# A change to a kernel

A Trainium2 kernel in raw Bass for eight cores. Each change is traced through the code before it is run; then its result is given, and at the end why.

## The inputs

From the reference program:

~~~python
D_MODEL = 1024
BATCH = 8
SEQ = 2048
DEPTH = 2
N_A_LAYERS = DEPTH // 2
N_B_LAYERS = DEPTH - N_A_LAYERS
HEAD_DIM = 64
RWKV_HEADS = D_MODEL // HEAD_DIM
DECAY_LORA = 64
AAA_LORA = 64
GATE_LORA = 160
ATTN_HEADS = D_MODEL // HEAD_DIM
KV_HEADS = 4
GROUP = ATTN_HEADS // KV_HEADS
WINDOW = 128
BLOCK = 128
D_FF = 2816
CONV_WIDTH = 3
RMS_EPS = 1e-6
GN_EPS = 64e-5
NEG_INF = -1e30
def setup_inputs(seed: int = 0) -> dict:
    key = jax.random.key(seed)
    ks = jax.random.split(key, 27)
    nrm = lambda k, shape, scale: jax.random.normal(k, shape, jnp.float32) * scale
    D, NA, NB = D_MODEL, N_A_LAYERS, N_B_LAYERS
    return {
        'x': nrm(ks[0], (BATCH, SEQ, D), 1.0),
        'norm_g': 1.0 + nrm(ks[1], (DEPTH, 4, D), 0.05),
        'mu': jax.random.uniform(ks[2], (NA, 6, D), jnp.float32),
        'w_rkv': nrm(ks[3], (NA, 3, D, D), D ** -0.5),
        'w_decay0': jax.random.uniform(ks[4], (NA, D), jnp.float32, -6.5, -1.5),
        'w_decay1': nrm(ks[5], (NA, D, DECAY_LORA), D ** -0.5),
        'w_decay2': nrm(ks[6], (NA, DECAY_LORA, D), 0.1 * DECAY_LORA ** -0.5),
        'a0': nrm(ks[7], (NA, D), 0.1),
        'a1': nrm(ks[8], (NA, D, AAA_LORA), D ** -0.5),
        'a2': nrm(ks[9], (NA, AAA_LORA, D), 0.5 * AAA_LORA ** -0.5),
        'g1': nrm(ks[10], (NA, D, GATE_LORA), D ** -0.5),
        'g2': nrm(ks[11], (NA, GATE_LORA, D), GATE_LORA ** -0.5),
        'k_k': 0.85 + nrm(ks[12], (NA, D), 0.05),
        'k_a': 1.0 + nrm(ks[13], (NA, D), 0.05),
        'r_k': nrm(ks[14], (NA, RWKV_HEADS, HEAD_DIM), 0.1),
        'gn_g': 1.0 + nrm(ks[15], (NA, D), 0.05),
        'gn_b': nrm(ks[16], (NA, D), 0.01),
        'w_o_rwkv': nrm(ks[17], (NA, D, D), D ** -0.5),
        'kv_g': 1.0 + nrm(ks[18], (D,), 0.05),
        'w_kv': nrm(ks[19], (D, 2 * KV_HEADS * HEAD_DIM), D ** -0.5),
        'w_q': nrm(ks[20], (NB, D, ATTN_HEADS * HEAD_DIM), D ** -0.5),
        'sinks': nrm(ks[21], (NB, ATTN_HEADS), 0.5),
        'w_o_attn': nrm(ks[22], (NB, ATTN_HEADS * HEAD_DIM, D), (ATTN_HEADS * HEAD_DIM) ** -0.5),
        'w_up': nrm(ks[23], (DEPTH, D, 2 * D_FF), D ** -0.5),
        'conv_w': nrm(ks[24], (DEPTH, CONV_WIDTH, 2 * D_FF), CONV_WIDTH ** -0.5),
        'conv_b': nrm(ks[25], (DEPTH, 2 * D_FF), 0.01),
        'w_down': nrm(ks[26], (DEPTH, D_FF, D), D_FF ** -0.5),
    }
~~~

## The kernel

This version passes the check below. Parts that the changes do not touch are left out, as marked.

~~~python
import numpy as np
import concourse.bass as bass
import concourse.mybir as mybir
from contextlib import ExitStack
from concourse.bass_utils import run_bass_kernel_spmd
F32 = mybir.dt.float32
BF16 = mybir.dt.bfloat16
AF = mybir.ActivationFunctionType
ALU = mybir.AluOpType
AX = mybir.AxisListType
T, D, DFF = 2048, 1024, 2816
NCST = 1352
NPAR = 544
C0 = float(np.exp(-0.5))
OFF_X = 0
OFF_H = 65536
OFF_Z = 98432
# ... lines 18 to 23 stand in the diff
        self.e = None
    def wait_ge(self, sem, val):
        if self.done.get(id(sem), 0) < val:
            self.done[id(sem)] = val
            self.e.wait_ge(sem, val)
class KB:
    def __init__(self, nc, es, dram):
# ... lines 31 to 40 left out
        self.hT = self.bf(OFF_H, 8 * 2049).rearrange("p (c t) -> p c t", c=8)
# ... lines 42 to 49 left out
    def sem(self, name):
        if name not in self.sems:
            self.sems[name] = self.nc.alloc_semaphore(name)
        return self.sems[name]
# ... lines 54 to 56 left out
    def f32(self, off, n):
        assert off % 4 == 0 and off + 4 * n <= ASZ, (off, n)
        return self.arena[:, off // 4: off // 4 + n]
# ... lines 60 to 71 left out
    def bank(self, b, lo=0, hi=512):
        return self.pp[b // 2][:, (b % 2) * 512 + lo: (b % 2) * 512 + hi]
    def bankb(self, b, lo=0, hi=1024):
        v = self.pp[b // 2][:, (b % 2) * 512: (b % 2) * 512 + 512].bitcast(BF16)
        return v[:, lo:hi]
# ... lines 77 to 110 left out
    for tg in range(4):
        free(tg)
        e.dma_start(out=k.xT[:, tg, :, :], in_=k.d["x"][tg, :, :, :]).then_inc(d_x[tg], 16)
def rwkv(k):
    d, hT = k.d, k.hT
    k.zT = hT
    k.wreset(OFF_X)
    A = lambda n, dt: k.walloc(n, dt, OFF_H)
# ... lines 119 to 149 left out
    ab = [A(1024, BF16).rearrange("p (n t) -> p n t", n=8) for _ in range(4)]
    out_at = k.wtop
    mix = [A(8 * 512, BF16).rearrange("p (k t) -> p k t", k=8) for _ in range(3)]
# ... lines 153 to 158 stand in the diff
    gq = A(6 * 512, BF16).rearrange("p (g t) -> p g t", g=6)
    Bz = A(6 * 512, F32).rearrange("p (g t) -> p g t", g=6)
    th = A(1024, F32)
# ... lines 162 to 194 left out
    NU = 32
    SLOTS = range(-1, NU + 2)
    AB = k.pp[0]
    BC, BD, BE = k.bank(2), k.bank(3), k.bank(4)
    d_wr = [k.sem("d_wr0"), k.sem("d_wr1")]
    d_cst, v_set, d_x, d_lw, d_l2 = k.sem("d_cst"), k.sem("v_set"), [k.sem("d_x%d" % i) for i in range(4)], k.sem("d_lw"), k.sem("d_l2")
    a_nsq, p_ns, a_nl, a_nr, v_h, g_h0, g_lw, g_xx = (
        k.sem(n) for n in ("a_nsq", "p_ns", "a_nl", "a_nr", "v_h", "g_h0", "g_lw", "g_xx"))
    p_lo, a_lo, v_xx, v_mix = (k.sem(n) for n in ("p_lo", "a_lo", "v_xx", "v_mix"))
    p_wa, a_th, a_t1, v_sc, a_ex, g_pc = (k.sem(n) for n in ("p_wa", "a_th", "a_t1", "v_sc", "a_ex", "g_pc"))
    p_k, a_kk, p_n8, v_d8, v_rd8, p_d, v_m, v_k2 = (k.sem(n) for n in ("p_k", "a_kk", "p_n8", "v_d8", "v_rd8", "p_d", "v_m", "v_k2"))
    g_A, g_kka, g_kb, v_bt, g_kt, p_r, v_r, v_rkr = (k.sem(n) for n in ("g_A", "g_kka", "g_kb", "v_bt", "g_kt", "p_r", "v_r", "v_rkr"))
    p_v, a_v, p_g, a_g, p_bo, v_bv, v_B = (k.sem(n) for n in ("p_v", "a_v", "p_g", "a_g", "p_bo", "v_bv", "v_B"))
    p_vt, a_vt, p_bk, a_bk = (k.sem(n) for n in ("p_vt", "a_vt", "p_bk", "a_bk"))
    p_ab, v_ab, p_mn, v_mn, p_ak, v_ak, g_T0, p_X, a_X, p_T, v_T = (
# ... lines 210 to 215 stand in the diff
    def sp(e, w):
        e.dma_start(out=k.cst[:], in_=d["cst"][:, :]).then_inc(d_cst, 16)
        e.dma_start(out=k.par[:, 0:NPAR], in_=d["par"][:, :]).then_inc(d_cst, 16)
        load_x(k, e, w, d_x, lambda tg: None)
    def pe(e, w):
# ... lines 221 to 224 left out
        def hidden(tg, v):
# ... lines 226 to 229 left out
            w.wait_ge(a_vt, v)
            w.wait_ge(v_bv, v)
            w.wait_ge(a_bk, v)
            for bk, lo, hi in ((5, 0, 128), (6, 128, 256), (7, 256, 288)):
                out = k.bank(bk)[0:hi - lo, :]
                for kk in range(8):
                    e.matmul(out, la[:, kk, lo:hi], hT[:, kk, cur], start=kk == 0, stop=False)
                for kk in range(8):
                    ins = e.matmul(out, lb[:, kk, lo:hi], hT[:, kk, prev], start=False, stop=kk == 7)
                ins.then_inc(p_lo, 1)
        def logits(v):
            tg, c = v // 8, v % 8
            cf = slice(c * 128, (c + 1) * 128)
            w.wait_ge(a_vt, v)
            w.wait_ge(a_lo, 3 * tg + 3)
            w.wait_ge(v_bv, v)
            e.matmul(k.bank(5), wd2a2[0:64, cf], wa[tg % 2][0:64, :], start=True, stop=True)
            e.matmul(k.bank(6), wd2a2[64:128, cf], wa[tg % 2][64:128, :], start=True, stop=True).then_inc(p_wa, 1)
        def key(v, part):
            w.wait_ge(v_mix, 8 * (v // 8) + 8)
            w.wait_ge(d_wr[v % 2], 16 * (v // 2 + 1))
            w.wait_ge(a_bk, v)
# ... lines 252 to 296 left out
        def key_tokens(v):
            w.wait_ge(v_B, v + 1)
            w.wait_ge(v_bt, v + 1)
            w.wait_ge(g_kt, v + 1)
# ... lines 301 to 321 left out
        def matrices_k(u):
            w.wait_ge(g_kt, u + 1)
# ... lines 324 to 354 left out
        def step_w(s):
            q = s // 8
            if s % 8 == 0:
                w.wait_ge(v_ak, 2 * q + 2)
                w.wait_ge(a_vt, 2 * q + 2)
                w.wait_ge(a_bk, 2 * q + 2)
                w.wait_ge(v_T, 5 * (2 * q + 2))
                w.wait_ge(g_S0, 2)
            w.wait_ge(v_Sb, s)
            for j, u, n, c in units_of(s):
                for h in range(2):
                    out = BD[hs[h], j * 64:(j + 1) * 64]
                    e.matmul(out, ak[u % 4][hs[h], n, 0:64], tok[u % 5][hs[h], 0, n, :], start=True, stop=False)
                    ins = e.matmul(out, ar[u % 5][hs[h], n, 0, :], Sb[n % 2][hs[h], c, :], start=False, stop=True)
            ins.then_inc(p_W, 1)
        def step_u(s):
            w.wait_ge(a_W, s + 1)
            for j, u, n, c in units_of(s):
                for h in range(2):
                    ins = e.matmul(BD[hs[h], 128 + j * 64:128 + (j + 1) * 64], Tf[u % 4][hs[h], n, :], Wb[hs[h], j, :], start=True, stop=True)
            ins.then_inc(p_U, 1)
        def step_s(s):
            w.wait_ge(a_U, s + 1)
            for j, u, n, c in units_of(s):
                for h in range(2):
                    out = BD[hs[h], 256 + j * 64:256 + (j + 1) * 64]
                    e.matmul(out, tok[u % 5][hs[h], 1, n, :], Ub[hs[h], j, :], start=True, stop=False)
                    ins = e.matmul(out, tok[u % 5][hs[h], 2, n, :], tok[u % 5][hs[h], 0, n, :], start=False, stop=True)
            ins.then_inc(p_S, 1)
        def step_y(s):
            w.wait_ge(a_U, s + 1)
            w.wait_ge(v_t, s // 4)
            for j, u, n, c in units_of(s):
                for h in range(2):
                    out = BE[hs[h], j * 256 + (n % 4) * 64:j * 256 + (n % 4 + 1) * 64]
                    e.matmul(out, Sb[n % 2][hs[h], c, :], ar[u % 5][hs[h], n, 1, :], start=True, stop=False)
                    e.matmul(out, Ub[hs[h], j, :], ab[u % 4][hs[h], n, 64:128], start=False, stop=False)
                    ins = e.matmul(out, tok[u % 5][hs[h], 0, n, :], ak[u % 4][hs[h], n, 64:128], start=False, stop=True)
            ins.then_inc(p_Y, 1)
        def variance(m):
            w.wait_ge(a_y, m + 1)
            for tb in range(4):
                ins = e.matmul(k.bank(4, 2 * tb, 2 * tb + 2), ysq[:, tb * 128:(tb + 1) * 128], hsel, start=True, stop=True)
            ins.then_inc(p_var, 1)
# ... lines 399 to 404 stand in the diff
            for c in range(8):
                w.wait_ge(a_nsq, 8 * tg + c + 1)
                ins = e.matmul(k.bank(tg % 2), k.onesb, nsq[tg % 2][:, c, :], start=c == 0, stop=c == 7)
            ins.then_inc(p_ns, 1)
# ... lines 409 to 415 stand in the diff
            if b: matrices_b(u)
            if u >= 3: variance(u - 3)
            if a: key(v, 0)
            if ch: step_w(s)
# ... lines 420 to 425 left out
            if ch: step_u(s)
            if a: key_norm(v)
            if ch: step_s(s)
            if b: power(u, 1)
            if u >= 3: output_scale(u - 3)
            if a: receptance(v, 2)
            if ch: step_w(s + 1)
# ... lines 433 to 436 left out
            if ch: step_u(s + 1)
            if ch: step_y(s)
# ... lines 439 to 441 left out
            if ch: step_s(s + 1)
            if b: power(u, 4)
            if ch: step_w(s + 2)
            if ch: step_y(s + 1)
            if ch: step_u(s + 2)
# ... lines 447 to 451 left out
            if ch: step_s(s + 2)
            if b: inverse(u, 5)
            if a: value(v, 3)
            if ch: step_y(s + 2)
            if a: bonus(v)
            if ch: step_w(s + 3)
            if ch: step_u(s + 3)
            if a: value_tokens(v)
            if b: inverse(u, 6)
            if a: key_tokens(v)
# ... lines 462 to 469 stand in the diff
            w.wait_ge(p_g, 8 * (tg - 1))
            w.wait_ge(p_lo, 3 * tg + 1)
            e.activation(wa[tg % 2][0:64, :], k.bank(5)[0:64, :], AF.Tanh)
            e.activation(wa[tg % 2][64:128, :], k.bank(5)[64:128, :], AF.Copy).then_inc(a_lo, 1)
# ... lines 474 to 494 left out
        def decays(v):
            w.wait_ge(v_sc, v + 1)
            w.wait_ge(g_kt, v)
            w.wait_ge(g_kb, v)
            w.wait_ge(g_A, v)
            w.wait_ge(v_r, v)
            w.wait_ge(g_pc, v)
            e.activation(t3[:, :, 1:65], eight(cum), AF.Exp, scale=-0.5 * C0)
            e.activation(t2, cum, AF.Exp, bias=mln2, scale=0.5 * C0).then_inc(a_ex, 1)
        def value(v):
            w.wait_ge(p_v, v + 1)
            w.wait_ge(p_vt, v - 1)
            w.wait_ge(v_bv, v - 1)
            e.activation(vfm[v % 2], k.bank(5), AF.Copy).then_inc(a_v, 1)
        def gate(v):
            g = v // 2
            w.wait_ge(p_g, v + 1)
            w.wait_ge(g_z, 2 * (g - 3) + 2)
            e.activation(gq[:, (g % 3) * 2 + v % 2, :], k.bank(7), AF.Identity, scale=gng8(v % 8)).then_inc(a_g, 1)
        def value_tokens(v):
            w.wait_ge(p_vt, v + 1)
            w.wait_ge(p_Y, chain_done((v - 5) // 2))
            e.activation(tok[v % 5][:, 0], eight(k.bank(5)), AF.Copy).then_inc(a_vt, 1)
        def key_tokens(v):
            w.wait_ge(p_bk, v + 1)
            e.activation(tok[v % 5][:, 1:3], k.bankb(7).rearrange("p (x n i) -> p x n i", x=2, n=8), AF.Copy).then_inc(a_bk, 1)
        def powers(u, s):
            w.wait_ge(p_X, 5 * u + s)
            w.wait_ge(p_T, 5 * u + max(s - 2, 0))
            if s < 5:
                e.activation(XX[s % 2].rearrange("p x n s -> p (x n s)"), AB[:, :], AF.Copy).then_inc(a_X, 1)
            else:
                e.activation(XX[s % 2][:, 1], eight(AB[:, 512:1024]), AF.Copy).then_inc(a_X, 1)
        def step_w(s):
            w.wait_ge(p_W, s + 1)
            e.activation(Wb.rearrange("p c i -> p (c i)"), BD[:, 0:128], AF.Copy, scale=-1.0).then_inc(a_W, 1)
        def step_u(s):
            w.wait_ge(p_U, s + 1)
            w.wait_ge(p_Y, s)
            e.activation(Ub.rearrange("p c i -> p (c i)"), BD[:, 128:256], AF.Copy).then_inc(a_U, 1)
        def output(m):
            w.wait_ge(p_Y, 4 * m + 4)
            w.wait_ge(p_var, m)
# ... lines 538 to 543 stand in the diff
            e.activation(nsq[tg % 2][:, c, :], X(tg, c), AF.Square).then_inc(a_nsq, 1)
        def norm_rstd(tg):
            w.wait_ge(d_cst, 32)
            w.wait_ge(p_ns, tg + 1)
# ... lines 548 to 551 left out
        for tg in range(4):
# ... lines 553 to 557 left out
        for u in SLOTS:
            v, b, a, ch = u + 1, 0 <= u < NU, u + 1 < NU, u >= 2
            s = 4 * (u - 2)
            if a: rates(v)
# ... lines 562 to 567 stand in the diff
            if b: powers(u, 2)
            if ch: step_u(s + 1)
            if b: powers(u, 3)
            if ch: step_w(s + 2)
# ... lines 572 to 577 stand in the diff
            if ch: step_u(s + 3)
            if a: value_tokens(v)
# ... lines 580 to 585 stand in the diff
            w.wait_ge(p_v, 8 * tg)
            w.wait_ge(g_kb, 8 * tg)
            w.wait_ge(g_kt, 8 * tg)
            w.wait_ge(v_bt, 8 * tg)
            w.wait_ge(v_rkr, 8 * tg)
            def delta(kk):
                e.tensor_tensor(xx[kk % 2], hT[:, kk, prev], hT[:, kk, cur], ALU.subtract).then_inc(v_xx, 1)
# ... lines 593 to 595 left out
            for kk in range(8):
# ... lines 597 to 603 left out
                for i, mu in enumerate((0, 2, 3)):
                    ins = e.scalar_tensor_tensor(mix[i][:, kk, :], xx[kk % 2], k.pcol(8 + mu, kk), hT[:, kk, cur], ALU.mult, ALU.add)
# ... lines 606 to 613 left out
        def key(v):
# ... lines 615 to 617 left out
            w.wait_ge(g_kt, v)
# ... lines 619 to 631 left out
        def key_scale(v):
            w.wait_ge(p_d, v + 1)
            w.wait_ge(g_kb, v + 1)
# ... lines 635 to 644 left out
        def bonus(v):
# ... lines 646 to 649 left out
            e.tensor_tensor(rmb, k.bank(6), vfm[v % 2], ALU.mult).then_inc(v_bv, 1)
            w.wait_ge(v_bv, v + 1)
            w.wait_ge(a_g, v + 1)
            w.wait_ge(g_z, 2 * (g - 3) + 2)
# ... lines 654 to 672 left out
        def step_s(s):
            q, n = s // 8, s % 8
            c = (2 * q) % 8
            w.wait_ge(p_S, s + 1)
            w.wait_ge(g_Sf, s)
            w.wait_ge(v_Sb, s)
            e.tensor_tensor(St, BD[:, 256:384].rearrange("p (c i) -> p c i", c=2), Sf[:, c:c + 2, :], ALU.add).then_inc(v_St, 1)
            w.wait_ge(v_St, s + 1)
            w.wait_ge(p_Y, s)
            w.wait_ge(g_pc, 2 * q + 2)
            e.tensor_tensor(Sb[(n + 1) % 2][:, c:c + 2, :], St, pcs[:, q % 3, :, n:n + 1].to_broadcast([128, 2, 64]), ALU.mult).then_inc(v_Sb, 1)
        def variance(m):
            w.wait_ge(p_var, m + 1)
            w.wait_ge(g_rs, 3 * m)
            e.tensor_scalar(e8, k.bank(4, 0, 8), eps64, None, ALU.add).then_inc(v_e8, 1)
        def normalise(m):
# ... lines 689 to 694 stand in the diff
            e.tensor_scalar(k.par[:, NPAR:NPAR + 48], k.par[:, 64:112], -1.0, 1.0, ALU.mult, ALU.add)
            e.tensor_scalar(k.par[:, NPAR + 48:NPAR + 64], k.par[:, 112:128], 0.5, None, ALU.mult)
            e.tensor_scalar(k.par[:, NPAR + 64:NPAR + 72], k.par[:, 136:144], -2.0, 2.0, ALU.mult, ALU.add)
# ... lines 698 to 700 left out
        def normed(tg, c):
            w.wait_ge(a_nr, tg + 1)
            e.scalar_tensor_tensor(hT[:, c, 1 + tg * 512: 1 + (tg + 1) * 512], X(tg, c), k.pcol(0, c), nr[tg % 2],
                                   ALU.mult, ALU.mult).then_inc(v_h, 1)
        constants()
        for tg in range(4):
# ... lines 707 to 709 left out
        for u in SLOTS:
            v, b, a, ch = u + 1, 0 <= u < NU, u + 1 < NU, u >= 2
            s = 4 * (u - 2)
            if b: matrices_b(u)
            if u >= 3: variance(u - 3)
# ... lines 715 to 717 left out
            if ch: step_s(s)
            if u >= 3: normalise(u - 3)
            if a: key_norm(v)
# ... lines 721 to 726 stand in the diff
            if ch: step_s(s + 2)
            if b: factor(u, 5)
            if a: bonus(v)
# ... lines 730 to 737 stand in the diff
            e.dma_start(out=wr[v % 2].rearrange("p i k f -> p (i k f)"), in_=d["w_rkv"][v % 8, :, :]).then_inc(d_wr[v % 2], 16)
        def out_weights():
            w.wait_ge(p_k, NU)
            w.wait_ge(p_r, NU)
            w.wait_ge(p_v, NU)
            e.dma_start(out=w_out, in_=d["w_o_rwkv"][:, :, :]).then_inc(d_wo, 16)
# ... lines 744 to 747 left out
        def chunk_decay(v):
# ... lines 749 to 752 left out
            e.tensor_copy(pcs[:, g % 3, v % 2, :], t3[:, :, 64]).then_inc(g_pc, 1)
        def products(v):
# ... lines 755 to 764 left out
            e.tensor_tensor(kt[v % 2], k2, t2, ALU.mult).then_inc(g_kt, 1)
            w.wait_ge(g_kka, v + 1)
            e.tensor_tensor(kkn, kkn, t2, ALU.mult).then_inc(g_kb, 1)
        def variance(m):
            w.wait_ge(v_e8, m + 1)
            w.wait_ge(g_rs, 3 * m)
            e.tensor_tensor(rs8, e8, mhalf, ALU.pow).then_inc(g_rs, 1)
            w.wait_ge(g_rs, 3 * m + 1)
            w.wait_ge(p_rs, m)
            e.tensor_copy(rsx[:, 0, :], rs8).then_inc(g_rs, 1)
            w.wait_ge(g_rs, 3 * m + 2)
            e.tensor_tensor(rsx[:, 1, :], rs8, rsx[:, 0, :], ALU.subtract).then_inc(g_rs, 1)
        def step_s(s):
            q, n = s // 8, s % 8
            c = (2 * q) % 8
            w.wait_ge(v_St, s + 1)
            w.wait_ge(g_pc, 2 * q + 2)
            e.tensor_tensor(Sf[:, c:c + 2, :], St, pcs[:, q % 3, :, n:n + 1].to_broadcast([128, 2, 64]), ALU.mult).then_inc(g_Sf, 1)
        def output(m):
# ... lines 784 to 795 left out
            e.tensor_tensor(k.zT[:, c:c + 2, tb:tb + 256], yv, Bz[:, g:g + 2, ts], ALU.add).then_inc(g_z, 1)
# ... lines 797 to 806 left out
        def low_rank():
            w.wait_ge(d_lw, 48)
            w.wait_ge(v_set, 1)
            for lo, hi, i in ((0, 64, 1), (64, 128, 4), (128, 288, 5)):
                mu_bc = k.par[:, 64 + i * 8: 72 + i * 8].unsqueeze(2).to_broadcast([128, 8, hi - lo])
                om_bc = k.par[:, NPAR + i * 8: NPAR + i * 8 + 8].unsqueeze(2).to_broadcast([128, 8, hi - lo])
                e.tensor_tensor(la[:, :, lo:hi], raw[:, :, lo:hi], om_bc, ALU.mult)
                ins = e.tensor_tensor(lb[:, :, lo:hi], raw[:, :, lo:hi], mu_bc, ALU.mult)
            ins.then_inc(g_lw, 1)
        def first_delta(kk):
            w.wait_ge(v_mix, kk - 1)
            e.tensor_tensor(xx[kk % 2], hT[:, kk, 0:512], hT[:, kk, 1:513], ALU.subtract).then_inc(g_xx, 1)
        low_rank_loads()
        for c in range(8):
            ins = e.memset(hT[:, c, 0:1], 0.0)
# ... lines 822 to 836 left out
        for kk in range(2, 8):
            first_delta(kk)
        for u in SLOTS:
            v, b, a, ch = u + 1, 0 <= u < NU, u + 1 < NU, u >= 2
            s = 4 * (u - 2)
# ... lines 842 to 848 stand in the diff
            if ch: step_s(s + 1)
# ... lines 850 to 855 stand in the diff
    k.run(pe=pe, act=act, dve=dve, pool=pool, sp=sp)
def tail(k):
    d = k.d
    R = [OFF_H + 45056, OFF_H + 61440]
    RG, RO, RR, RC, RW, RF = OFF_H, OFF_H + 77824, OFF_H + 94208, OFF_H + 102400, OFF_H + 118784, OFF_H + 131072
    RS = RF + 960
    hF = [k.bf(R[hf], 8 * 1024).rearrange("p (c t) -> p c t", c=8) for hf in range(2)]
    of = [k.f32(R[hf], 8 * 512).rearrange("p (c t) -> p c t", c=8) for hf in range(2)]
    G = k.bf(RG, 22 * 1024).rearrange("p (k t) -> p k t", k=22)
    ox = k.f32(RO, 8 * 512).rearrange("p (c t) -> p c t", c=8)
    osq = [k.bf(RR + 1024 * i, 512) for i in range(4)]
    r = [k.f32(RR + 4096 + 2048 * i, 512) for i in range(2)]
    cv = [k.f32(RC + 4096 * i, 1024) for i in range(4)]
    wup = [k.bf(RW + 2048 * i, 8 * 128).rearrange("p (k f) -> p k f", k=8) for i in range(6)]
    wdn = [k.bf(RW + 6144 * i, 22 * 128).rearrange("p (k f) -> p k f", k=22) for i in range(2)]
    halo = k.f32(RF, 44 * 2).rearrange("p (c t) -> p c t", c=44)
    hc = k.f32(RF + 384, 44 * 2).rearrange("p (c t) -> p c t", c=44)
# ... lines 873 to 881 stand in the diff
    wq = k.bf(R[0], 8 * 1024).rearrange("p (k f) -> p k f", k=8)
    wo = k.bf(R[1], 8 * 1024).rearrange("p (k f) -> p k f", k=8)
    wkv = k.bf(RC, 8 * 512).rearrange("p (k f) -> p k f", k=8)
    hA = k.bf(RC + 8192, 8 * 512).rearrange("p (c t) -> p c t", c=8)
    o = k.f32(RO, 8 * 512).rearrange("p (c t) -> p c t", c=8)
    qT = [k.bf(x, 8 * 512).rearrange("p (c t) -> p c t", c=8) for x in (RW, RR)]
    stg = [k.f32(RS, 512), k.f32(RS + 2048, 512)]
    rs = k.f32(RS, 512)
    k.wreset(RG)
# ... lines 891 to 897 left out
    assert k.wtop >= RG + 19 * 2048
    pr = k.walloc(512, F32, R[0])
    sq = [k.walloc(512, BF16, R[0]) for _ in range(2)] + [k.bf(RS + 2048 + 1024 * i, 512) for i in range(2)] + [
        k.bf(RW + 8192 + 1024 * i, 512) for i in range(4)]
# ... lines 902 to 922 left out
    sinks = k.par[:, 528:544]
    no_first = k.cst[:, 1348:1349]
    NB = 64
# ... lines 926 to 933 stand in the diff
    p_up, a_cv, v_c1, v_hc, v_cv, a_ge, g_G = (k.sem(n) for n in ("p_up", "a_cv", "v_c1", "v_hc", "v_cv", "a_ge", "g_G"))
    p_dn, p_d7, v_do, a_dq, p_ds, a_dl, a_dr, g_dm, v_dx, v_lo, v_ly, d_y = (
        k.sem(n) for n in ("p_dn", "p_d7", "v_do", "a_dq", "p_ds", "a_dl", "a_dr", "g_dm", "v_dx", "v_lo", "v_ly", "d_y"))
    d_stg, a_stg, d_woa, g_ini, v_ini = [k.sem("d_stg0"), k.sem("d_stg1")], k.sem("a_stg"), k.sem("d_woa"), k.sem("g_ini"), k.sem("v_ini")
    g_sq, p_pre, a_ln, a_rs, v_hh, p_kk, v_kk, p_vv, a_vv, g_vz, p_qq, a_qq, v_qq = (
        k.sem(n) for n in ("g_sq", "p_pre", "a_ln", "a_rs", "v_hh", "p_kk", "v_kk", "p_vv", "a_vv", "g_vz", "p_qq", "a_qq", "v_qq"))
    p_sc, v_mx, a_P, p_PT, v_PT, p_o, v_rd, v_o, p_oT, a_oT = (
        k.sem(n) for n in ("p_sc", "v_mx", "a_P", "p_PT", "v_PT", "p_o", "v_rd", "v_o", "p_oT", "a_oT"))
    p_wo, a_wo, g_osq, p_post, a_pln, a_pr, g_or, v_xx = (
        k.sem(n) for n in ("p_wo", "a_wo", "g_osq", "p_post", "a_pln", "a_pr", "g_or", "v_xa"))
    def pe(e, w):
        def pre_stat(l, tg):
            w.wait_ge(a_fln, 4 * l + tg - 1)
            if l == 0 and tg == 2:
                w.wait_ge(a_zl, 4)
            if l == 1:
                w.wait_ge(a_pln, 3 if tg < 2 else 4)
                w.wait_ge(a_wo, 24 if tg < 2 else 32)
            for c in range(8):
                w.wait_ge(a_fsq, squared(l, tg) + c + 1)
                ins = e.matmul(k.bank(6 + tg % 2), k.onesb, sqs(l, tg, c), start=c == 0, stop=c == 7)
            ins.then_inc(p_fss, 1)
        def up(l, hf, n):
# ... lines 957 to 959 left out
            if n >= 3:
                w.wait_ge(v_cv, N - 2)
            elif hf == 1:
# ... lines 963 to 969 stand in the diff
                tg = 2 * hf + g
                w.wait_ge(v_fh, 32 * l + 8 * tg + 8)
                for kk in range(8):
# ... lines 973 to 997 left out
        def down_stat(l, hf, oc, lo=0, hi=2):
# ... lines 999 to 1001 left out
            for g in range(lo, hi):
# ... lines 1003 to 1115 left out
            for c in range(8):
                ins = e.transpose(k.bankb(BO, c * 128, (c + 1) * 128), otok[b % 2][:, c * 128:(c + 1) * 128], k.identb)
            ins.then_inc(p_oT, 1)
# ... lines 1119 to 1126 stand in the diff
            ins.then_inc(p_zo, 1)
        def z_stat(q):
            tg, oc = q // 8, q % 8
            w.wait_ge(a_zl, tg - 1)
            if tg == 3:
                w.wait_ge(a_fln, 1)
            w.wait_ge(a_zq, q + 1)
            e.matmul(k.bank(zbank(tg)), k.onesb, zsq[q % 2], start=oc == 0, stop=oc == 7).then_inc(p_zs, 1)
        def layer(l):
            for hf in range(2):
                for n in range(44):
                    up(l, hf, n)
                    if l == 1 and hf == 0 and n == 0: post_stat(3)
                    if hf == 0 and n in (18, 26): pre_stat(l, 2 + (n - 18) // 8)
                    if hf == 1 and n == 0: down_stat(l, 0, 7)
                for oc in range(8):
# ... lines 1143 to 1156 stand in the diff
        att_keys(0, 1)
        for j in range(2):
            att_values(0, j)
# ... lines 1160 to 1162 left out
        for s in range(NB + 3):
# ... lines 1164 to 1182 left out
            if s == NB - 7: pre_stat(1, 0)
            if s == NB: pre_stat(1, 1)
        for oc in range(8):
            out_proj(3, oc)
        layer(1)
        down_stat(1, 1, 7, 1, 2)
    def act(e, w):
        def pre_square(l, tg, c):
# ... lines 1191 to 1197 stand in the diff
                w.wait_ge(p_qq, 32)
                if tg >= 2:
                    w.wait_ge(p_wo, 32)
            e.activation(sqs(l, tg, c), X(tg, c), AF.Square).then_inc(a_fsq, 1)
        def pre_rstd(l, tg):
            w.wait_ge(p_fss, 4 * l + tg + 1)
            if l == 0:
                w.wait_ge(g_zn, 32 if tg >= 2 else 0)
                w.wait_ge(v_fh, 8 * (tg - 1))
            else:
                w.wait_ge(v_hh, 32)
                w.wait_ge(v_fh, 32 + 8 * min(tg, 2))
            e.activation(rr(l, tg), k.bank(6 + tg % 2), AF.Ln, bias=k.eps_rms, scale=1.0 / D).then_inc(a_fln, 1)
            w.wait_ge(a_fln, 4 * l + tg + 1)
            e.activation(rr(l, tg), rr(l, tg), AF.Exp, scale=-0.5).then_inc(a_frs, 1)
        def bias(l, hf, n):
# ... lines 1214 to 1216 left out
            if l == 0 and hf == 0:
                w.wait_ge(v_zx, 16)
# ... lines 1219 to 1250 left out
        def att_values(n, j):
# ... lines 1252 to 1255 left out
            e.activation(vt[:, b:b + 2, :, 0:64], k.bank(bk6(n) + 1 - j).rearrange("p (b h f) -> p b h f", b=2, h=4), AF.Copy).then_inc(a_vv, 1)
        def att_queries(n, c):
# ... lines 1258 to 1261 left out
            e.activation(qT[n % 2][:, c, :], k.bank(bk6(n)), AF.Copy, scale=0.125).then_inc(a_qq, 1)
# ... lines 1263 to 1268 left out
        def out_copy(p, oc):
            w.wait_ge(p_wo, 8 * p + oc + 1)
            w.wait_ge(v_xx, 8 * p)
            w.wait_ge(v_dx, 32)
            e.activation(o[:, oc, :], k.bank(6 + oc % 2), AF.Copy).then_inc(a_wo, 1)
        def turn_o(b):
            w.wait_ge(p_oT, b + 1)
            w.wait_ge(p_wo, 8 * (b // 4))
            e.activation(oT[:, :, (b % 4) * 128:(b % 4 + 1) * 128], k.bankb(BO).rearrange("p (c t) -> p c t", c=8), AF.Copy).then_inc(a_oT, 1)
        def stage(i):
            w.wait_ge(d_stg[i % 2], 16 * (i // 2 + 1))
            if i < 16:
                w.wait_ge(v_dx, 16)
                out, gain = wq[:, i // 2, (i % 2) * 512:(i % 2 + 1) * 512], k.pcol(4, i // 2)
            else:
# ... lines 1284 to 1299 stand in the diff
            w.wait_ge(p_zs, 8 * tg + 8)
            w.wait_ge(g_zn, 8 * tg)
            e.activation(zr, k.bank(zbank(tg)), AF.Ln, bias=k.eps_rms, scale=1.0 / D).then_inc(a_zl, 1)
            w.wait_ge(a_zl, tg + 1)
            e.activation(zr, zr, AF.Exp, scale=-0.5).then_inc(a_zr, 1)
        def layer(l):
            for hf in range(2):
# ... lines 1307 to 1313 stand in the diff
                        down_rstd(l, 0, 0)
                        down_rstd(l, 0, 1)
                    if l == 0 and hf == 1 and 26 <= n < 42: stage(n - 26)
                    if n % 2 == 1: gelu(l, hf, n - 1)
                for oc in range(8):
                    if l == 0 and hf == 1 and oc < 4:
                        stage(16 + 2 * oc)
                        stage(17 + 2 * oc)
                    for g in range(2):
                        down_square(l, hf, oc, g)
# ... lines 1324 to 1337 stand in the diff
        for c in (2, 4, 6):
            att_queries(0, c)
        att_norm(1)
        for s in range(NB + 3):
# ... lines 1342 to 1344 left out
            if 1 <= t <= 3 and 2 <= l <= 5:
                out_copy(t - 1, 2 * l - 4)
                out_copy(t - 1, 2 * l - 3)
# ... lines 1348 to 1354 left out
            if t == 3: pre_square(1, l // 8, l % 8)
            if s == NB - 6: pre_rstd(1, 0)
            if s == NB + 1: pre_rstd(1, 1)
        for oc in range(8):
            out_copy(3, oc)
        layer(1)
    def dve(e, w):
        def scaled(l, tg, c):
            w.wait_ge(a_frs, 4 * l + tg + 1)
            if l == 1:
                w.wait_ge(p_qq, 32)
# ... lines 1366 to 1372 stand in the diff
            H = 2 * l + hf
            N, ch, C, ps = 44 * H + n, chan(n), cv[n % 4], pair(hf, n)
            w.wait_ge(a_cv, N + 1)
# ... lines 1376 to 1401 left out
        def att_scaled(n, lo=0, hi=8):
            w.wait_ge(a_rs, n + 1)
            w.wait_ge(p_qq, 8 * n)
            for c in range(lo, hi):
# ... lines 1406 to 1433 left out
                            rd[i % 4].rearrange("p (j x) -> p j x", j=2).unsqueeze(3).to_broadcast([128, 2, 2, 64]),
                            ALU.mult).then_inc(v_o, 1)
        def att_update(p, oc):
# ... lines 1437 to 1443 stand in the diff
        def z_update(tg, oc):
            w.wait_ge(d_x[tg], 32)
            w.wait_ge(g_zn, 8 * tg + oc + 1)
            e.scalar_tensor_tensor(X(tg, oc), yo[tg][oc], k.pcol(1, oc), X(tg, oc), ALU.mult, ALU.add).then_inc(v_zx, 1)
# ... lines 1448 to 1450 left out
            w.wait_ge(v_lo, 3 * g + oc - 4)
            e.tensor_tensor(X(2 + g, oc), X(2 + g, oc), O(1, oc, g), ALU.add).then_inc(v_ly, 1)
        def layer(l):
# ... lines 1454 to 1460 stand in the diff
                    if hf == 1 and 8 <= n < 24: update(l, 0, (n - 8) // 8, (n - 8) % 8)
                if hf == 0: halo_parts(l)
                for oc in range(8):
                    for g in range(2):
# ... lines 1465 to 1479 stand in the diff
        e.memset(skz, 0.0).then_inc(v_ini, 1)
        w.wait_ge(v_ini, 1)
        e.tensor_tensor(skf, sinks, skb, ALU.subtract)
# ... lines 1483 to 1492 left out
        for s in range(NB + 3):
# ... lines 1494 to 1507 left out
            if t == 3 and 11 <= l <= 14:
                scaled(1, 0, 2 * l - 22)
                scaled(1, 0, 2 * l - 21)
        for c in range(8):
            scaled(1, 1, c)
# ... lines 1513 to 1524 left out
    def pool(e, w):
        def up_load(l, hf, n):
# ... lines 1527 to 1533 left out
            elif l == 0:
                w.wait_ge(v_zx, 17 if n == 5 else 0)
# ... lines 1536 to 1549 left out
            e.dma_start(out=wdn[oc % 2], in_=d["w_down"][l, oc, :, :, :]).then_inc(d_wdn[oc % 2], 16)
        def gated(l, hf, i):
            H = 2 * l + hf
            w.wait_ge(a_ge, 22 * H + i + 1)
# ... lines 1554 to 1560 stand in the diff
                if i >= 19:
                    w.wait_ge(p_post, 4)
                    w.wait_ge(g_or, 32)
            b = 2 * (i % 2)
# ... lines 1565 to 1593 left out
        def z_norm(tg, oc):
            w.wait_ge(a_zr, tg + 1)
            e.tensor_tensor(yo[tg][oc], yo[tg][oc], zr, ALU.mult).then_inc(g_zn, 1)
        def layer(l):
# ... lines 1598 to 1605 stand in the diff
                    if n == 40: down_load(l, hf, 0)
                    if n == 43: down_load(l, hf, 1)
                    if n % 2 == 1: gated(l, hf, n // 2)
# ... lines 1609 to 1617 left out
        for tg in range(2):
            for oc in range(8):
                z_norm(tg, oc)
        w.wait_ge(v_fh, 16)
        z_norm(2, 0)
# ... lines 1623 to 1629 left out
        for oc in range(8):
# ... lines 1631 to 1633 left out
        for oc in range(8):
# ... lines 1635 to 1653 left out
        for oc in range(8):
# ... lines 1655 to 1661 left out
    def sp(e, w):
        load_x(k, e, w, d_x, lambda tg: None)
        w.wait_ge(v_zx, 24)
# ... lines 1665 to 1668 left out
        for hf in range(2):
# ... lines 1670 to 1679 left out
def build():
# ... lines 1681 to 1689 left out
    with ExitStack() as es:
        k = KB(nc, es, dram)
        for i in range(4):
            k.sem("d_x%d" % i)
        k.sem("d_wo")
        before = list(k.sems)
# ... lines 1696 to 1713 left out
    kk = np.arange(256)[None, :]
# ... lines 1715 to 1773 left out
~~~

## The check

Each version is built for the chip and then run in the instruction-level simulator with its race detector on. The run must end, and the outputs must be finite and agree with the reference within bounds. A version can fail by a data race, a semaphore race, a deadlock, NaN or inf, wrong values, a read of memory that it has not written, or a refusal by the build. The simulator fills memory that was never written with NaN and refuses most reads of bytes that still belong to an earlier tile.

## Change 1, to the kernel above

~~~diff
--- before.py
+++ after.py
@@ -18,6 +18,8 @@
 OFF_W = 131200
 ASZ = 201664
 OFF_WO = OFF_H + 61440
+EARLY_OUT = [[98432, 100480, 102528, 104576, 143360, 154752, 146560, 148608],
+             [169088, 171136, 177280, 179328, 181376, 197568, 199616, 173184]]
 class Waits:
     def __init__(self):
         self.done = {}
@@ -153,6 +155,7 @@
     assert out_at <= OFF_WO and OFF_WO + 16384 <= k.wtop
     w_out = k.bf(OFF_WO, 8 * 1024).rearrange("p (k f) -> p k f", k=8)
     d_wo = k.sem("d_wo")
+    yo = [[k.f32(a, 512) for a in g] for g in EARLY_OUT]
     ak = [A(1024, BF16).rearrange("p (n t) -> p n t", n=8) for _ in range(4)]
     Tf = [A(512, BF16).rearrange("p (n t) -> p n t", n=8) for _ in range(4)]
     at_n = k.wtop
@@ -210,6 +213,7 @@
         k.sem(n) for n in ("p_ab", "v_ab", "p_mn", "v_mn", "p_ak", "v_ak", "g_T0", "p_X", "a_X", "p_T", "v_T"))
     g_S0, p_W, a_W, p_U, a_U, p_S, v_St, v_Sb, g_Sf, p_Y = (
         k.sem(n) for n in ("g_S0", "p_W", "a_W", "p_U", "a_U", "p_S", "v_St", "v_Sb", "g_Sf", "p_Y"))
+    p_zi, a_zi, v_zi = k.sem("p_zi"), k.sem("a_zi"), k.sem("v_zi")
     a_y, p_var, v_e8, g_rs, p_rs, v_t, g_z1, g_z = (k.sem(n) for n in ("a_y", "p_var", "v_e8", "g_rs", "p_rs", "v_t", "g_z1", "g_z"))
     def chain_done(group):
         return 8 * (group + 1)
@@ -399,6 +403,22 @@
         def output_scale(m):
             w.wait_ge(g_rs, 3 * m + 3)
             spread(4, rsx).then_inc(p_rs, 1)
+        def out_part(q, lo, hi):
+            tg, oc = q // 8, q % 8
+            if lo == 0:
+                w.wait_ge(d_wo, 16)
+                w.wait_ge(g_z, 8 * (tg + 1))
+                if q < 3:
+                    w.wait_ge(a_vt, NU)
+                    w.wait_ge(v_bv, NU)
+                    w.wait_ge(a_bk, NU)
+                else:
+                    w.wait_ge(v_zi if q % 2 else a_zi, (q - 3) // 2 + 1)
+            for kk in range(lo, hi):
+                ins = e.matmul(k.bank(5 + q % 3), w_out[:, kk, oc * 128:(oc + 1) * 128], hT[:, kk, tg * 512:(tg + 1) * 512],
+                               start=kk == 0, stop=kk == 7)
+            if hi == 8:
+                ins.then_inc(p_zi, 1)
         def norm_stat(tg):
             w.wait_ge(v_set, 1)
             w.wait_ge(a_nl, tg - 1)
@@ -409,7 +429,7 @@
         for tg in range(4):
             norm_stat(tg)
         hidden(0, 0)
-        for u in SLOTS:
+        for u in range(-1, NU):
             v, b, a, ch = u + 1, 0 <= u < NU, u + 1 < NU, u >= 2
             s = 4 * (u - 2)
             if a: logits(v)
@@ -462,8 +482,46 @@
             if ch: step_y(s + 3)
             if ch: step_s(s + 3)
             if a and v % 8 == 7 and v < 31: hidden(v // 8 + 1, v + 1)
+        for u in range(NU, NU + 2):
+            s, q = 4 * (u - 2), 4 * (u - NU)
+            variance(u - 3)
+            step_w(s)
+            if q: out_part(q - 1, 4, 6)
+            step_u(s)
+            if q: out_part(q - 1, 6, 8)
+            step_s(s)
+            out_part(q, 0, 4)
+            output_scale(u - 3)
+            step_w(s + 1)
+            out_part(q, 4, 6)
+            step_u(s + 1)
+            step_y(s)
+            out_part(q, 6, 8)
+            step_s(s + 1)
+            out_part(q + 1, 0, 4)
+            step_w(s + 2)
+            step_y(s + 1)
+            out_part(q + 1, 4, 6)
+            step_u(s + 2)
+            out_part(q + 1, 6, 8)
+            step_s(s + 2)
+            step_y(s + 2)
+            out_part(q + 2, 0, 4)
+            step_w(s + 3)
+            out_part(q + 2, 4, 6)
+            step_u(s + 3)
+            out_part(q + 2, 6, 8)
+            step_y(s + 3)
+            step_s(s + 3)
+            out_part(q + 3, 0, 4)
+        out_part(7, 4, 8)
+        out_part(8, 0, 8)
         variance(NU - 1)
+        out_part(9, 0, 8)
+        out_part(10, 0, 8)
         output_scale(NU - 1)
+        for q in range(11, 16):
+            out_part(q, 0, 8)
     def act(e, w):
         def hidden(tg):
             w.wait_ge(p_wa, 8 * (tg - 1))
@@ -538,6 +596,14 @@
             w.wait_ge(g_z, m)
             e.activation(y, BE, AF.Copy)
             e.activation(ysq, BE, AF.Square).then_inc(a_y, 1)
+        def out_copy(q):
+            w.wait_ge(p_zi, q + 1)
+            if q >= 8:
+                w.wait_ge(g_z, 30)
+                w.wait_ge(g_kt, NU)
+                w.wait_ge(g_kb, NU)
+                w.wait_ge(g_pc, NU)
+            e.activation(yo[q // 8][q % 8], k.bank(5 + q % 3), AF.Copy).then_inc(a_zi, 1)
         def norm_square(tg, c):
             w.wait_ge(d_x[tg], 16)
             w.wait_ge(p_ns, tg - 1)
@@ -562,6 +628,7 @@
             if ch: step_w(s)
             if a: key_square(v)
             if ch: step_u(s)
+            if u == NU + 1: out_copy(3)
             if b: powers(u, 1)
             if a: decays(v)
             if ch: step_w(s + 1)
@@ -572,6 +639,7 @@
             if b: powers(u, 4)
             if a: gate(v)
             if ch: step_u(s + 2)
+            if u >= NU: out_copy(4 * (u - NU) + 1)
             if b: powers(u, 5)
             if a: value(v)
             if ch: step_w(s + 3)
@@ -580,6 +648,8 @@
             if a: key_tokens(v)
             if a and v % 8 == 7 and v < 31: hidden(v // 8 + 1)
             if ch: output(u - 2)
+        for q in range(7, 16, 2):
+            out_copy(q)
     def dve(e, w):
         def mixed(tg):
             cur, prev = slice(1 + tg * 512, 513 + tg * 512), slice(tg * 512, tg * 512 + 512)
@@ -689,6 +759,14 @@
             w.wait_ge(p_rs, m + 1)
             w.wait_ge(a_y, m + 1)
             e.tensor_tensor(y, k.bank(4), y, ALU.mult).then_inc(v_t, 1)
+        def out_copy(q):
+            w.wait_ge(p_zi, q + 1)
+            if q >= 8:
+                w.wait_ge(g_z, 30)
+                w.wait_ge(g_kt, NU)
+                w.wait_ge(g_kb, NU)
+                w.wait_ge(g_pc, NU)
+            e.tensor_copy(yo[q // 8][q % 8], k.bank(5 + q % 3)).then_inc(v_zi, 1)
         def constants():
             w.wait_ge(d_cst, 32)
             e.tensor_copy(k.cstb[:], k.cst[:])
@@ -721,6 +799,7 @@
             if b: factor(u, 2)
             if a: receptance(v)
             if ch: step_s(s + 1)
+            if u >= NU: out_copy(4 * (u - NU))
             if b: factor(u, 3)
             if a: key_scale(v)
             if b: factor(u, 4)
@@ -730,8 +809,13 @@
             if b: factor(u, 6)
             if a and v % 8 == 7 and v < 31: mixed(v // 8 + 1)
             if ch: step_s(s + 3)
+            if u >= NU: out_copy(4 * (u - NU) + 2)
         variance(NU - 1)
+        out_copy(8)
+        out_copy(10)
         normalise(NU - 1)
+        out_copy(12)
+        out_copy(14)
     def pool(e, w):
         def weights(v):
             w.wait_ge(p_v, v - 1)
@@ -842,7 +926,6 @@
             if b: one(u)
             if u >= 3: variance(u - 3)
             if u + 2 < NU: weights(u + 2)
-            if u == NU - 1: out_weights()
             if ch: step_s(s)
             if a: products(v)
             if u >= 3: output(u - 3)
@@ -850,6 +933,7 @@
             if ch: step_s(s + 2)
             if ch: step_s(s + 3)
             if a: chunk_decay(v)
+            if v == NU - 1: out_weights()
         variance(NU - 1)
         output(NU - 1)
         w.wait_ge(g_z, NU)
@@ -873,9 +957,8 @@
     hx = k.f32(RF + 768, 44)
     zT = k.zT
     wz = k.bf(OFF_WO, 8 * 1024).rearrange("p (k f) -> p k f", k=8)
-    RZ = OFF_H + 32832
-    z2 = [RW + 10240] + [RZ + 2048 * i for i in range(5)] + [RS, RS + 2048]
-    yo = [[k.f32(a + 2048 * c, 512) for c in range(8)] for a in (RO, RC)] + [[k.f32(a, 512) for a in z2]]
+    z2 = [RW + 10240, RO + 7296, RO + 9344, RO + 13440, RG + 41088] + [RG + 4098 * c for c in (2, 4, 6)]
+    yo = [[k.f32(a, 512) for a in g] for g in EARLY_OUT + [z2]]
     yo.append(yo[0])
     zsq = [k.bf(RR + 1024 * i, 512) for i in range(2)]
     zr = k.f32(RR + 2048, 512)
@@ -926,8 +1009,8 @@
     S = [k.pp[0], k.pp[1]]
     BPT, BO = 4, 5
     d_wo, d_x = k.sem("d_wo"), [k.sem("d_x%d" % i) for i in range(4)]
-    p_zo, v_zc, a_zc, a_zq, p_zs, a_zl, a_zr, g_zn, v_zx = (
-        k.sem(n) for n in ("p_zo", "v_zc", "a_zc", "a_zq", "p_zs", "a_zl", "a_zr", "g_zn", "v_zx"))
+    p_zo, v_zc, a_zq, p_zs, a_zl, a_zr, g_zn, v_zx = (
+        k.sem(n) for n in ("p_zo", "v_zc", "a_zq", "p_zs", "a_zl", "a_zr", "g_zn", "v_zx"))
     d_wup = [k.sem("d_wup%d" % i) for i in range(6)]
     d_wdn = [k.sem("d_wdn0"), k.sem("d_wdn1")]
     a_fsq, p_fss, a_fln, a_frs, v_fh = (k.sem(n) for n in ("a_fsq", "p_fss", "a_fln", "a_frs", "v_fh"))
@@ -963,7 +1046,6 @@
                 w.wait_ge(v_do, 16 * (H - 1) + 12 + 2 * n)
             elif l == 0:
                 w.wait_ge(v_zc, 16)
-                w.wait_ge(a_zc, 16)
                 if n == 2:
                     w.wait_ge(a_zl, 3)
             for g in range(2):
@@ -1119,8 +1201,8 @@
         def z_out(q):
             tg, oc = q // 8, q % 8
             w.wait_ge(d_wo, 16)
-            if q >= 4:
-                w.wait_ge(v_zc if q % 2 == 0 else a_zc, q // 2 - 1)
+            if q >= 20:
+                w.wait_ge(v_zc, q - 19)
             for kk in range(8):
                 ins = e.matmul(k.bank(q % 4), wz[:, kk, oc * 128:(oc + 1) * 128], zT[:, kk, tg * 512:(tg + 1) * 512],
                                start=kk == 0, stop=kk == 7)
@@ -1143,14 +1225,17 @@
                     down(l, hf, oc)
                     if 0 < oc < 7 or oc == 7 and hf == 0: down_stat(l, hf, oc - 1)
                     if l == 0 and hf == 1 and oc == 5: att_stat(0)
-        for q in range(32):
+        for i in range(12):
+            z_out(16 + i)
+            z_stat(2 * i)
+            z_stat(2 * i + 1)
+        for q in range(28, 31):
             z_out(q)
-            if q >= 3: z_stat(q - 3)
-            if q == 23: pre_stat(0, 0)
-        z_stat(29)
-        z_stat(30)
+        pre_stat(0, 0)
+        z_out(31)
+        for q in range(24, 32):
+            z_stat(q)
         pre_stat(0, 1)
-        z_stat(31)
         layer(0)
         att_keys(0, 0)
         down_stat(0, 1, 7, 1, 2)
@@ -1191,7 +1276,7 @@
             if l == 0:
                 w.wait_ge(v_zx, 8 * tg + c + 1)
                 if tg >= 2:
-                    w.wait_ge(p_zo, 32)
+                    w.wait_ge(p_zo, 16)
             else:
                 w.wait_ge(v_xx, 8 * tg + 8)
                 w.wait_ge(p_vv, 8)
@@ -1284,16 +1369,9 @@
                 w.wait_ge(g_G, 44)
                 out, gain = wkv[:, i - 16, :], k.pcol(21, i - 16)
             e.activation(out, stg[i % 2], AF.Copy, scale=gain).then_inc(a_stg, 1)
-        def z_copy(q):
-            w.wait_ge(p_zo, q + 1)
-            if q >= 24:
-                w.wait_ge(v_zx, q - 23)
-            e.activation(yo[q // 8][q % 8], k.bank(q % 4), AF.Copy).then_inc(a_zc, 1)
         def z_square(q):
-            if q % 2 == 0:
-                w.wait_ge(v_zc, q // 2 + 1)
-            else:
-                w.wait_ge(a_zc, q // 2 + 1)
+            if q >= 16:
+                w.wait_ge(v_zc, q - 15)
             w.wait_ge(p_zs, q - 1)
             e.activation(zsq[q % 2], yo[q // 8][q % 8], AF.Square).then_inc(a_zq, 1)
         def z_rstd(tg):
@@ -1307,7 +1385,7 @@
                 for n in range(44):
                     bias(l, hf, n)
                     if l == 1 and hf == 0 and n == 0: post_norm(3)
-                    if l == 0 and hf == 0 and n == 7: z_rstd(3)
+                    if l == 0 and hf == 0 and n == 11: z_rstd(3)
                     if hf == 0 and 10 <= n < 26: pre_square(l, 2 + (n - 10) // 8, (n - 10) % 8)
                     if hf == 0 and n in (19, 27): pre_rstd(l, 2 + (n - 19) // 8)
                     if hf == 1 and n == 0:
@@ -1324,14 +1402,20 @@
                     if l == 0 and hf == 1 and oc == 5: att_norm(0)
             down_rstd(l, 1, 0)
             down_rstd(l, 1, 1)
-        for q in range(32):
-            if q % 2 == 1: z_copy(q)
+        for q in range(10):
             z_square(q)
-            if q in (10, 18, 26): z_rstd(q // 8 - 1)
-            if 13 <= q < 21: pre_square(0, 0, q - 13)
-            if q == 25: pre_rstd(0, 0)
-            if q >= 24: pre_square(0, 1, q - 24)
+        z_rstd(0)
+        for q in range(10, 24):
+            z_square(q)
+        z_rstd(1)
+        for c in range(8):
+            pre_square(0, 0, c)
+        pre_rstd(0, 0)
+        for c in range(8):
+            z_square(24 + c)
+            pre_square(0, 1, c)
         pre_rstd(0, 1)
+        z_rstd(2)
         layer(0)
         for j in range(2):
             att_values(0, j)
@@ -1366,7 +1450,7 @@
                 if tg >= 2:
                     w.wait_ge(p_wo, 32)
             elif tg >= 2:
-                w.wait_ge(p_zo, 32)
+                w.wait_ge(p_zo, 16)
             e.scalar_tensor_tensor(hF[tg // 2][:, c, (tg % 2) * 512:(tg % 2 + 1) * 512], X(tg, c), k.pcol(4 * l + 2, c), rr(l, tg),
                                    ALU.mult, ALU.mult).then_inc(v_fh, 1)
         def conv(l, hf, n):
@@ -1437,7 +1521,7 @@
             w.wait_ge(g_or, 8 * p + oc + 1)
             e.scalar_tensor_tensor(X(p, oc), o[:, oc, :], k.pcol(5, oc), X(p, oc), ALU.mult, ALU.add).then_inc(v_xx, 1)
         def z_copy(q):
-            w.wait_ge(p_zo, q + 1)
+            w.wait_ge(p_zo, q - 15)
             if q >= 24:
                 w.wait_ge(v_zx, q - 23)
             e.tensor_copy(yo[q // 8][q % 8], k.bank(q % 4)).then_inc(v_zc, 1)
@@ -1454,7 +1538,9 @@
             for hf in range(2):
                 for n in range(44):
                     conv(l, hf, n)
-                    if l == 0 and hf == 0 and 1 <= n < 16: z_update(2 + n // 8, n % 8)
+                    if l == 0 and hf == 0 and 1 <= n < 24 and n % 3 > 0:
+                        i = 2 * (n // 3) + n % 3
+                        if i < 16: z_update(2 + i // 8, i % 8)
                     if l == 1 and hf == 0 and 2 <= n < 10: att_update(3, n - 2)
                     if hf == 0 and 21 <= n < 29: scaled(l, 2, n - 21)
                     if hf == 0 and 29 <= n < 37: scaled(l, 3, n - 29)
@@ -1465,15 +1551,17 @@
                         w.wait_ge(v_dx, 16 * (2 * l + hf))
                         down_copy(l, hf, oc, g)
                     if l == 0 and hf == 1 and oc == 5: att_scaled(0)
-        for q in range(32):
-            if q % 2 == 0: z_copy(q)
-            if 12 <= q < 20: z_update(0, q - 12)
-            if 22 <= q < 30: z_update(1, q - 22)
-            if q >= 26: scaled(0, 0, q - 26)
-        for c in range(6, 8):
-            scaled(0, 0, c)
-        for c in range(8):
-            scaled(0, 1, c)
+        for i in range(16):
+            z_copy(16 + i)
+            if 5 <= i < 11:
+                for c in ((0,), (1, 2), (3,), (4, 5), (6,), (7,))[i - 5]: z_update(0, c)
+            if 12 <= i:
+                for c in ((0,), (1, 2), (3,), (4, 5))[i - 12]: z_update(1, c)
+        z_update(1, 6)
+        z_update(1, 7)
+        for tg in range(2):
+            for c in range(8):
+                scaled(0, tg, c)
         z_update(2, 0)
         layer(0)
         e.tensor_copy(skb, sinks)
@@ -1554,7 +1642,7 @@
             w.wait_ge(v_cv, 44 * H + 2 * i + 2)
             w.wait_ge(p_dn, 8 * H)
             if l == 0 and hf == 0:
-                w.wait_ge(p_zo, 32)
+                w.wait_ge(p_zo, 16)
                 w.wait_ge(v_zx, 24 if i >= 16 else 0)
             if l == 1 and hf == 0:
                 w.wait_ge(p_wo, 32)
@@ -1598,8 +1686,9 @@
             for hf in range(2):
                 for n in range(44):
                     if n + 5 < 44: up_load(l, hf, n + 5)
-                    if l == 0 and hf == 0 and n < 7: z_norm(2, n + 1)
-                    if l == 0 and hf == 0 and 7 <= n < 15: z_norm(3, n - 7)
+                    if l == 0 and hf == 0 and n < 23 and n % 3 < 2:
+                        i = 2 * (n // 3) + n % 3 + 1
+                        if i < 16: z_norm(2 + i // 8, i % 8)
                     if l == 1 and hf == 0 and n < 2:
                         for oc in range(4):
                             out_norm(3, 4 * n + oc)
~~~

### Trace

1. The diff, in order.
- EARLY_OUT: sixteen 2048-byte homes, for projection blocks q = 0..15.
- rwkv: views `yo`; new semaphores `p_zi`, `a_zi`, `v_zi`.
- PE: `out_part` on banks 5 to 7, placed in slots u = 32, 33 and after them.
- ACT and DVE: `out_copy` of odd and even q.
- Pool: `out_weights` moves from u = 31 to the end of u = 30.
- tail: `z2` and `yo` get new addresses; `a_zc` goes; `p_zo` and `v_zc` now count q = 16..31 only; `z_out`, `z_stat`, `z_square`, `z_rstd`, `pre_square` and the z_updates are reordered.
- layer(0): `z_rstd(3)` moves from n = 7 to n = 11; `z_update` (DVE) and `z_norm` (Pool) are thinned to two of every three n.

2. `out_weights` waits for `p_k`, `p_r`, `p_v` at 32. Could Pool block at u = 30? It stands after Pool's `step_s(s + 3)`, which needs the PE's own `step_s(s + 3)`, and that follows `value(v, 3)` for v = 31. The counts are already met. The target lies inside `mix`, by the assert, and the three counts retire its readers.

3. Banks 5 to 7: q = 0, 1, 2 wait for `a_vt`, `v_bv`, `a_bk` at 32, so the last per-unit readers are done. q = 3 wants `v_zi` 1 (q = 0, DVE), q = 4 wants `a_zi` 1 (q = 1), q = 5 wants `v_zi` 2 (q = 2), q = 15 wants `v_zi` 7 (q = 12). Each names the copy that frees the same bank. Closed.

4. Do these waits make a cycle? At u = 32, q = 0 finishes before PE `step_s(s + 1)`; DVE copies it just after its own `step_s(s + 1)`. ACT's `out_copy(1)` follows its `step_u(s + 2)`, and the PE ends q = 1 right after issuing its `step_u(s + 2)`. At the end, `out_copy(10)` on DVE needs `out_part(10)`, which needs `a_zi` 4 (q = 7, after ACT's `output(31)`), not `normalise(31)`. No cycle. The operand `g_z >= 8 * (tg + 1)` is 8 or 16, one group of eight outputs per tg.

5. Early homes. The address steps fit ak at 146560 and Tf at 154752, gq at 158848, Bz at 164992, th at 177280. ak[0], ak[1], Tf[0], Tf[1] hold units 28 and 29, last read in s = 119, before any of q = 5..7 completes on the in-order PE. 169088, 171136, 173184 are Bz[2..4], groups 13 and 14; `g_z` 30 retires them. What lies at 98432, 181376 and 197568 in the rwkv part is left out, so that stays open.

6. tail, start. `z_out(20)` wants `v_zc` 1, the copy of q = 16 from bank 0: right. `z_copy(24)` wants `v_zx` 1, and `z_update(0,0)` comes at i = 5, ahead of i = 8. The PE's `pre_stat(0,0)` wants `a_fsq` 8, from squares that need only tg 0's updates. ACT's `z_square(24)` then needs `p_zs` 23, already given. `z_stat` of tg 3 needs `a_fln` 1, from `pre_rstd(0,0)`, which needs only `pre_stat(0,0)`. This part drains. `p_zo` ends at 16 and `v_zc` at 16, which agrees with the changed waits and with `up`'s `v_zc` 16.

7. G against the new `yo`. yo[2][5] at RG + 8196 touches G[4] and G[5]; `z_update(2,5)` is at DVE n = 7, and `gated(4)` waits for `v_cv` 10, from the later conv(9). yo[3] reaches G[16] to G[20]; `gated(16)` waits for `v_cv` 34, after DVE n = 22, where the last update sits. The Trainium skill's PSUM page calls the VectorE queue strict FIFO, so the count covers them.

8. The thinned loops by hand. Pool's index is `i = 2 * (n // 3) + n % 3 + 1`: n = 0 gives 1, n = 1 gives 2, n = 3 gives 3; n = 9 gives 7 (`z_norm(2,7)`, g_zn = 24); n = 10 gives 8; n = 18 gives 13; n = 19 gives 14; n = 20 is skipped; n = 21 gives 15, `z_norm(3,7)`. As g_zn is 17 after `z_norm(2,0)`, it is 31 after n = 19 and 32 only after n = 21.
ACT's `z_rstd(3)` at n = 11 wants g_zn 24, given at Pool n = 9. Pool n = 10 then waits for a_zr 4, from ACT n = 11, whose bias needs weights that Pool requested at n = 6. That passes.

9. Who else waits on g_zn? `pre_rstd`, for l = 0, has `w.wait_ge(g_zn, 32 if tg >= 2 else 0)`, and ACT calls it by `if hf == 0 and n in (19, 27): pre_rstd(l, 2 + (n - 19) // 8)`. So ACT at n = 19 stops until g_zn is 32. Before the change `z_norm(3,7)` stood at Pool n = 14. Can Pool now get to n = 21 while ACT stands there?

10. Pool at n = 19 issues `z_norm(3,6)`, then `if n % 2 == 1: gated(l, hf, n // 2)`, which is gated(0, 0, 9). Its first wait is `w.wait_ge(a_ge, 22 * H + i + 1)`, with H = 0 and i = 9: a_ge >= 10. ACT raises a_ge by its gelu, called as `if n % 2 == 1: gelu(l, hf, n - 1)`: n = 1 gives the first, n = 17 the ninth, n = 19 the tenth. The 22 per half matches the 22 odd n. In ACT's loop body that gelu line stands below the `pre_rstd` line of the same n.

11. Hence at n = 19: ACT waits in `pre_rstd(0,2)` for g_zn 32; Pool holds g_zn at 31 and waits in `gated(9)` for a_ge 10; the tenth gelu is queued behind ACT's wait, and `z_norm(3,7)` is two trips behind Pool's. Only Pool's `z_norm` raises g_zn. Does an earlier stop prevent reaching this? DVE's updates at n <= 19 need g_zn at most 30 (i = 13 at n = 19), and `pre_stat(0,2)` at PE n = 18 needs a_zl 4, given at ACT n = 11. Nothing breaks the circle.

12. Weighing: the unseen homes at 98432, 181376 and 197568 could hide a race, but that is only possible. The circle of step 11 holds on every schedule, since both queues keep their program order. The forecast is a hang in layer 0, first half, at n = 19.

Verdict before the run: it deadlocks (chance of passing: 3 in 100).

### Result

The version deadlocked.

~~~text
DeadlockException: Deadlock detected!
simulate(): machine quiescent with 5 timeline(s) still parked — deadlock:
  Core 0: ACT waits for PL, PL waits for ACT.
  Core 0: ACT is stuck at I-33464 (EventSemaphore, just before kernel.py:1295): g_zn (Sem111) is 31 and must be >= 32. PL I-37160 (TensorTensor, kernel.py:1684) would add 1, but comes 7 instructions after I-37153, where PL is stuck.
  Core 0: PL is stuck at I-37153 (EventSemaphore, just before kernel.py:1653): a_ge (Sem131) is 9 and must be >= 10. ACT I-33470 (Activation, kernel.py:1309) would add 1, but comes 6 instructions after I-33464, where ACT is stuck; 78 more instructions would add to it.
  Core 0: SP is stuck at I-37995 (EventSemaphore, just before kernel.py:1757): a_stg (Sem147) is 0 and must be >= 1. ACT I-33721 (Activation, kernel.py:1371) would add 1, but comes 257 instructions after I-33464, where ACT is stuck; 23 more instructions would add to it.
  Core 0: PE is stuck at I-25904 (EventSemaphore, just before kernel.py:1055): v_cv (Sem130) is 20 and must be >= 21. DVE I-35145 (TensorCopy, kernel.py:1464) would add 1, but comes 4 instructions after I-35141, where DVE is stuck; 155 more instructions would add to it.
  Core 0: DVE is stuck at I-35141 (EventSemaphore, just before kernel.py:1460): a_cv (Sem127) is 20 and must be >= 21. ACT I-33473 (Activation, kernel.py:1305) would add 1, but comes 9 instructions after I-33464, where ACT is stuck; 155 more instructions would add to it.
~~~

## Trying a fix

Steps 9 to 11 found it: `pre_rstd(0, 2)` is ACT's wait for g_zn 32 (at 31), and `gated(0, 0, 9)` is Pool's wait for a_ge 10 (at 9). The thinned `z_norm` loop is at fault; `z_norm(3, 7)` must precede that `gated`.

~~~diff
--- before.py
+++ after.py
@@ -1687,7 +1687,8 @@
                 for n in range(44):
                     if n + 5 < 44: up_load(l, hf, n + 5)
-                    if l == 0 and hf == 0 and n < 23 and n % 3 < 2:
+                    if l == 0 and hf == 0 and n < 20 and n % 3 < 2:
                         i = 2 * (n // 3) + n % 3 + 1
                         if i < 16: z_norm(2 + i // 8, i % 8)
+                        if n == 19: z_norm(3, 7)
                     if l == 1 and hf == 0 and n < 2:
                         for oc in range(4):
~~~

Pool already reached n = 19, and `z_norm(3, 7)` needs only a_zr 4, so g_zn reaches 32 before `gated` asks for the tenth gelu. The bound n < 20 drops the old call, so the total stays 32. DVE's last update at n = 22 and ACT's square at n = 25 still fit. The whole early phase ran without a report; what remains is a fault later in the run, behind left-out aliases. Chance of passing: 88 in 100.

The patched version passed the check.

The run confirms that `z_norm(3, 7)` ahead of the `gated` call at n = 19 cures the hang; the patched version was not run on a chip. No wait is added or loosened. It gives up the thinning at one place: n = 19 now issues two norms. Moving `pre_rstd` in ACT below the gelu of n = 19 would be another way to break the circle; DVE's `scaled(0, 2, 0)` at n = 21 waits for its `a_frs`, which limits how late it may stand.

## Why change 1 failed

A call that raises a semaphore must stand, in its engine's program order, ahead of any wait whose own fulfilment lies behind the consumer of that count. The order comes from the engines' queues and the waits in the code. Before the change the last norm stood five trips ahead of ACT's consumer, and no `gated` call ahead of that norm in Pool's order needed a gelu behind that consumer.

A chip would hang too (not run): the code's own semaphore waits form the circle, and the Trainium skill's page on hangs lists unsatisfiable waits as a cause.

The trace in hindsight. The forecast was right. Steps 8 to 11 decided it, and they hold. Step 5 left the homes at 98432, 181376 and 197568 open because their lines are left out, and read the Tf, gq, Bz and th addresses by fit. The patched version keeps EARLY_OUT and passes, which settles that doubt for the simulator only.

To carry over. When a loop that raises a semaphore is stretched over more trips, find the trip of its last increment and compare it with every wait on that count in the other engines' loops, including cross waits in the same trip.
